# A change to a kernel

A Trainium2 kernel in raw Bass. Each change is traced through the code before it is run; then its result is given, and at the end why.

## The inputs

From the reference program:

~~~python
D_MODEL = 1024
BATCH = 1
SEQ = 256
DEPTH = 4
N_MIXERS = 3
RET_HEADS = 4
RET_DK = D_MODEL // RET_HEADS
RET_DV = 2 * RET_DK
RET_CHUNK = 128
GN_EPS = 1e-5
LRU_WIDTH = (5 * D_MODEL) // 4
LRU_BLOCKS = 10
LRU_BLOCK_DIM = LRU_WIDTH // LRU_BLOCKS
CONV_WIDTH = 4
LRU_C = 8.0
MLA_HEADS = 8
MLA_NOPE = 128
MLA_ROPE = 64
MLA_V = 128
MLA_Q_RANK = 384
MLA_KV_RANK = 256
ATTN_BLOCK = 128
D_FF = 4 * D_MODEL
ROPE_BASE = 10000.0
LN_EPS = 1e-5
RMS_EPS = 1e-6
ALPHA = (2.0 * DEPTH) ** 0.25
BETA = (8.0 * DEPTH) ** -0.25
N_RET = (DEPTH + 2) // 3
N_LRU = (DEPTH + 1) // 3
N_MLA = DEPTH // 3
DEPTH_2 = 1
GRID_W = 64
DILATED_GROUPS = ((128, 1), (512, 4), (2048, 16))
N_GROUPS_A = len(DILATED_GROUPS)
HEADS_PER_GROUP_A = 8
HEAD_DIM_A = 64
N_HEADS_A = N_GROUPS_A * HEADS_PER_GROUP_A
GROUP_WIDTH_A = HEADS_PER_GROUP_A * HEAD_DIM_A
A_QKV_WIDTH = 3 * N_HEADS_A * HEAD_DIM_A
BAND_BLK = 64
N_HEADS_B = 8
N_KV_B = 2
GQA_GROUP_B = N_HEADS_B // N_KV_B
HEAD_DIM_B = 128
def setup_inputs(seed=0):
    out = dict(first_inputs(seed))
    for name, value in second_inputs(seed + 1).items():
        if name != "x":
            out[name + "_2"] = value
    return out
def setup_inputs(seed=0):
    import zlib
    import numpy as np
    out = dict(_drawn_inputs(seed))
    spreads = {}
    factors = {'ret_gn_g': 8.0,
     'lru_conv_b': 8.0,
     'lru_b_a': 8.0,
     'lru_b_x': 8.0,
     'mla_q_norm': 8.0,
     'mla_kv_norm': 8.0,
     'mla_w_uq': 3.061,
     'mix_norm_2': 6.994,
     'b_gate_2': 8.0,
     'q_norm_2': 8.0,
     'k_norm_2': 8.0,
     'ffn2_norm_2': 2.87}
    for name, (base, spread) in spreads.items():
        noise = np.random.default_rng([zlib.crc32(name.encode()), seed]).standard_normal(out[name].shape)
        drawn = base * np.exp(spread * noise) if base else spread * noise
        out[name] = __import__('jax').numpy.asarray(drawn.astype(out[name].dtype))
    for name, factor in factors.items():
        out[name] = (out[name] * factor).astype(out[name].dtype)
    return out
~~~

## The kernel

This version passes the check below. Parts that the changes do not touch are left out, as marked.

~~~python
from contextlib import ExitStack
import numpy as np
import concourse.bass as bass
from concourse import mybir
from concourse.alu_op_type import AluOpType as ALU
F32 = mybir.dt.float32
F32R = mybir.dt.float32r
I32 = mybir.dt.int32
ACT = mybir.ActivationFunctionType
AX_X = mybir.AxisListType.X
P = 128
D = 1024
S = 256
TT = S // P
KD = D // P
RET_ORDER = ("v0", "q0", "q1", "k0", "k1", "g0", "v1", "v2", "g1", "o0", "v3", "g2", "o1", "g3", "o2", "o3")
DEPTH = 4
# ... lines 18 to 22 left out
MLA_H, MLA_Q, MLA_KV, MLA_ROPE = 8, 384, 256, 64
# ... lines 24 to 28 left out
A_G, A_H, A_HD = 3, 8, 64
# ... lines 30 to 35 left out
C_ID = 0
C_RT = C_ID + P
C_AX = C_RT + P
C_INV = C_AX + 2 * TT * 64
C_KEEP = C_INV + 2
# ... lines 41 to 57 left out
    for layer in range(DEPTH):
# ... lines 59 to 74 left out
def program(nc, x, positions, slabs, consts, vecs1, vecs2, gains, qk_gain, rel_bias, out):
    WIDTH, FIRST = slab_widths()
# ... lines 77 to 79 left out
    with ctx:
        def sb(name, shape, dt=F32, where=ctx):
            return where.enter_context(nc.sbuf_tensor(name, shape, dt))
# ... lines 83 to 90 left out
        cst = sb("cst", [P, C_KEEP])
# ... lines 92 to 97 left out
        mv = sb("mv", [P, TT, 2])
# ... lines 99 to 111 left out
        ar = ExitStack()
# ... lines 113 to 123 left out
        ar = ExitStack()
# ... lines 125 to 142 left out
        ar = ExitStack()
# ... lines 144 to 148 left out
        ar = ExitStack()
# ... lines 150 to 157 left out
        ar.close()
        ar = ExitStack()
        m_qn = sb("m_qn", [P, MLA_H, S], F32, ar)
        m_qr = sb("m_qr", [P, MLA_H // 2, S], F32, ar)
        m_kn = sb("m_kn", [P, MLA_H, S], F32, ar)
# ... lines 163 to 187 stand in the diff
        ar = ExitStack()
        g_first = sb("g_first", [P, D], F32, ar)
        ar.close()
        oa_hi = sb("oa_hi", [P, 4, S], F32R, two)
        oa_lo = sb("oa_lo", [P, 4, S], F32R, two)
        ar = ExitStack()
        a_qk = [sb("a_qk0", [P, 4 * A_G, S], F32, ar)]
        ar.close()
        ar = ExitStack()
        hn = sb("hn", [P, TT, D], F32, ar)
        ar.close()
        b_x = sb("b_x", [P, TT, 1536], F32, two)
        ar = ExitStack()
# ... lines 201 to 205 left out
        ar = ExitStack()
# ... lines 207 to 215 left out
        ar = ExitStack()
# ... lines 217 to 219 left out
        er = ExitStack()
# ... lines 221 to 249 left out
        slab_used = sem("slab_used")
        bank_full = [sem(f"bank_full{i}") for i in range(4)]
# ... lines 252 to 305 left out
        qr_done = sem("qr_done")
# ... lines 307 to 325 left out
        mrg_lo_ready = sem("mrg_lo_ready")
        out_stored = sem("out_stored")
# ... lines 328 to 333 stand in the diff
        def take(*key, slot=None, times=1):
            if slot is None:
                slot = turn_of[0] % 4
                turn_of[0] += 1
            ticket[key] = (slot, uses[slot])
            uses[slot] += times
# ... lines 340 to 346 left out
        for g in range(A_G):
            take("bias", g)
        for layer in range(DEPTH):
# ... lines 350 to 382 left out
            elif layer % 3 == 1:
# ... lines 384 to 389 left out
            else:
                for s in range(2):
                    for t in range(TT):
                        take("c", s, t)
# ... lines 394 to 414 stand in the diff
            take_transposes(2 * layer + 1)
# ... lines 416 to 419 left out
            take("ffn", 0, slot, slot=slot, times=FFN_B)
# ... lines 421 to 431 stand in the diff
                    take("as", hd + 1, g)
            if hd in BESIDE_A:
                take(*BESIDE_A[hd][0])
            for g in range(A_G):
# ... lines 436 to 444 left out
        for hd in range(B_H):
# ... lines 446 to 459 left out
        def psum(*key):
            return bank[ticket[key][0]]
        def full(*key):
            slot, n = ticket[key]
            return bank_full[slot], n + 1
        def read(*key):
            slot, n = ticket[key]
            return bank_read[slot], n + 1
        def read_sem(*key):
            return bank_read[ticket[key][0]]
        released = {}
# ... lines 471 to 475 left out
        def by_down(slab_list, n):
# ... lines 477 to 480 left out
            released[slab_list[-1]] = (acc_full, 2 * acc_number(n) + 2)
        for layer in range(DEPTH):
            g0 = FIRST["mix", layer]
            if layer % 3 == 0:
                for i in range(4):
                    released[ret_slab(layer, "qk"[i // 2] + str(i % 2))] = full("qk", layer, 2 * i + 1)
                    released[ret_slab(layer, f"g{i}")] = full("g", layer, 2 * i + 1)
                    released[ret_slab(layer, f"v{i}")] = full("v", layer, i, 1)
                by_down([ret_slab(layer, f"o{i}") for i in range(4)], 2 * layer)
            elif layer % 3 == 1:
                for i in range(5):
                    released[g0 + i + (i > 2)] = full("lin", 2 * i + 1)
                released[g0 + 3] = full("ri", LRU_N - 1)
                by_down([g0 + 6 + i for i in range(3)], 2 * layer)
# ... lines 495 to 501 stand in the diff
            for b in range(MLP_B):
                s1, n1 = full("mlp", layer, 1)
                released[g0 if b == 0 else g0 + 2 * b - 1] = (s1, n1 + b)
                released[g0 + 2 + 2 * b if b < MLP_B - 1 else g0 + 2 * MLP_B - 1] = \
                    (down_done, (MLP_B - 1) * layer + b + 1) if b < MLP_B - 1 \
                    else (acc_full, 2 * acc_number(2 * layer + 1) + 2)
        for f in range(2):
            g0 = FIRST["ffn", f]
            for b in range(FFN_B):
                s1, n1 = full("ffn", f, 1)
                released[g0 if b == 0 else g0 + 2 * b - 1] = (s1, n1 + b)
                released[g0 + 2 + 2 * b if b < FFN_B - 1 else g0 + 2 * FFN_B - 1] = \
                    (ffn_down, (FFN_B - 1) * f + b + 1) if b < FFN_B - 1 \
                    else (acc_full, 2 * acc_number(2 * DEPTH + 1 + 2 * f) + 2)
        g0 = FIRST["hybrid"]
# ... lines 517 to 528 left out
        N_LN = 2 * DEPTH
        N_NORMS = N_LN + 4
        TR_AFTER = {n: n + 1 for n in range(N_LN - 1)}
        TR_AFTER.update({N_LN: N_LN, N_LN + 1: N_LN + 1, N_LN + 2: N_LN + 2})
        def normed_count(n, t):
            if n in (N_LN - 1, N_LN):
                return 2 * (N_LN - 1) + 2 * t + (n - N_LN + 1) + 1
            return 2 * n + t + 1
        AFTER_NORM = {}
        for layer in range(DEPTH):
            AFTER_NORM[2 * layer] = FIRST["mlp", layer]
            AFTER_NORM[2 * layer + 1] = FIRST["mix", layer + 1] if layer + 1 < DEPTH else FIRST["ffn", 0]
        AFTER_NORM.update({N_LN: None, N_LN + 1: FIRST["hybrid"], N_LN + 2: FIRST["ffn", 1], N_LN + 3: N_SLABS})
        HALVED = {}
        for f in range(2):
# ... lines 544 to 551 stand in the diff
        def gains_count(n):
            return 32 * (n + 1) if n < N_LN - 1 else 32 * N_LN + 16 if n == N_LN - 1 else 32 * N_LN + 16 * (n - N_LN + 1)
        block = ctx.enter_context(nc.Block())
        @block.sync
        def _(sp):
# ... lines 557 to 561 left out
            sp.dma_start(cst[:, :], consts[:, 0:C_KEEP]).then_inc(ident_loaded, 16)
# ... lines 563 to 591 left out
        def _(pool):
# ... lines 593 to 598 left out
            for n in range(N_NORMS):
# ... lines 600 to 617 left out
                if n == N_LN + 2:
                    pool.wait_ge(bias_stored, 16)
                    for hd in range(A_H):
                        if hd == 0:
                            pool.wait_ge(ht_hi_ready, 4 * (N_LN + 2))
                        if hd >= 2:
                            pool.wait_ge(*read("as", hd - 2, A_G - 1))
# ... lines 625 to 627 left out
                for g in BEFORE_NORM.get(n, []) + [AFTER_NORM[n]]:
# ... lines 629 to 638 left out
                    nc.gpsimd.tensor_tensor(w_lo[slot][:, half:], raw[slot][:, half:],
                                            w_hi[slot][:, half:].bitcast(F32), ALU.subtract).then_inc(lo_ready, 1)
        @block.tensor
        def _(pe):
            down_count = [0]
            def wait_free(*key):
                slot, n = ticket[key]
                if n > 0:
                    pe.wait_ge(bank_read[slot], n)
            def need(g):
                pe.wait_ge(lo_ready, g + 1)
# ... lines 650 to 653 left out
            def up_pair(key, g, offsets, kn, kstep, xhi, xlo, i0=0):
                s = g % 2
                wait_free(*key)
                for j, off in enumerate(offsets):
                    for k in range(kn):
                        if xhi is ht_hi:
                            need_ht(k)
                        a = k * kstep + off
                        m = up(psum(*key)[:, j * S:(j + 1) * S], w_hi[s][:, a:a + P], w_lo[s][:, a:a + P],
                               xhi[:, i0 + k, :], xlo[:, i0 + k, :], k == 0, k == kn - 1)
                m.then_inc(bank_full[ticket[key][0]], 1)
            def tokens(key, g, t, width, kn, kstep, off, xhi, xlo, i0=0):
                s = g % 2
                wait_free(*key)
                o = psum(*key)[:, 0:width]
                c = slice(t * P, (t + 1) * P)
                for k in range(kn):
                    if xhi is ht_hi:
                        need_ht(k, [t])
                    a = k * kstep + off
                    nc.tensor.matmul(o, xhi[:, i0 + k, c], w_hi[s][:, a:a + width], start=k == 0, stop=False)
                    nc.tensor.matmul(o, xhi[:, i0 + k, c], w_lo[s][:, a:a + width], start=False, stop=False)
                    m = nc.tensor.matmul(o, xlo[:, i0 + k, c], w_hi[s][:, a:a + width], start=False,
                                         stop=k == kn - 1)
                m.then_inc(bank_full[ticket[key][0]], 1)
# ... lines 679 to 697 left out
            def down_end(n, first, done, a, b, a_ahead=0, b_ahead=None):
                ga, kna, ahi, alo, ia, a_ready = a
                gb, knb, bhi, blo, ib, b_ready = b
                if b_ahead is None:
                    b_ahead = knb // 2
                a_ready()
                if first:
                    acc_free(n, 0)
                part(0, ga, ahi, alo, ia, range(kna), first)
                if first:
                    acc_free(n, 1)
                if a_ahead:
                    m = part(1, ga, ahi, alo, ia, range(a_ahead), first)
                    if a_ahead == kna:
                        m.then_inc(done, 1)
                b_ready()
                part(0, gb, bhi, blo, ib, range(knb), last=True, halves=(0,)).then_inc(acc_half, 1)
                part(0, gb, bhi, blo, ib, range(knb), last=True, halves=(1,)).then_inc(acc_full, 1)
                if a_ahead < kna:
                    part(1, ga, ahi, alo, ia, range(a_ahead, kna), first and a_ahead == 0).then_inc(done, 1)
                part(1, gb, bhi, blo, ib, range(knb), last=True, halves=(0,)).then_inc(acc_half, 1)
                n = N_LN if n == N_LN - 1 else n
                if n not in TR_AFTER:
                    part(1, gb, bhi, blo, ib, range(knb), last=True, halves=(1,)).then_inc(acc_full, 1)
                    return
                if b_ahead < knb:
                    part(1, gb, bhi, blo, ib, range(b_ahead), halves=(1,))
                    transposes(n, 0)
                    part(1, gb, bhi, blo, ib, range(b_ahead, knb), last=True, halves=(1,)).then_inc(acc_full, 1)
                else:
                    part(1, gb, bhi, blo, ib, range(knb), last=True, halves=(1,)).then_inc(acc_full, 1)
                    transposes(n, 0)
                transposes(n, 1)
            def transposes(n, t):
                source = h if n is None or n < N_LN else hn
                tr = 0 if n is None else TR_AFTER[n]
                for half in range(2):
# ... lines 735 to 742 left out
                    m.then_inc(bank_full[ticket[key][0]], 1)
# ... lines 744 to 750 left out
            def retention(layer):
# ... lines 752 to 764 left out
                def score(hd):
# ... lines 766 to 772 left out
                    m.then_inc(bank_full[ticket[key][0]], 1)
                def scores_values(hd):
                    pe.wait_ge(*read("sc", layer, hd))
                    for t in range(TT):
# ... lines 777 to 783 left out
                        m.then_inc(bank_full[ticket[key][0]], 1)
                def rows_transposed(hd):
                    for t in range(TT):
# ... lines 787 to 792 left out
                        m.then_inc(bank_full[ticket[key][0]], 1)
# ... lines 794 to 826 left out
            def lru(layer):
# ... lines 828 to 837 left out
                for n in range(LRU_N):
# ... lines 839 to 845 left out
                    m.then_inc(bank_full[ticket[key][0]], 1)
# ... lines 847 to 855 left out
            def mla(layer):
# ... lines 857 to 864 left out
                for i in range(3):
# ... lines 866 to 872 left out
                    m.then_inc(bank_full[ticket[key][0]], 1)
                key = ("rot", 0)
                wait_free(*key)
                pe.wait_ge(*read("ct", 2))
# ... lines 877 to 904 stand in the diff
                        m = nc.tensor.matmul(dst, m_qr[:, hd // 2, q0:q0 + P], m_kr[:, hd % 2, 0:keys],
                                             start=False, stop=True)
# ... lines 907 to 920 stand in the diff
                    for i in range(3):
                        m = nc.tensor.transpose(psum(*key)[:, i * P:(i + 1) * P],
                                                m_p[hd % 2][:, i * P:(i + 1) * P], ident)
# ... lines 924 to 929 stand in the diff
                    ob = psum("mo", hd // 2)
                    nc.tensor.matmul(ob[:, o:o + S], m_v[:, 0, hd * P:(hd + 1) * P], pt[:, 0:S],
                                     start=True, stop=False)
                    m = nc.tensor.matmul(ob[:, o + P:o + S], m_v[:, 1, hd * P:(hd + 1) * P], pt[:, S:S + P],
                                         start=False, stop=True)
                    if hd % 2 == 1:
                        m.then_inc(bank_full[ticket["mo", hd // 2][0]], 1)
                def heads_ready(i):
# ... lines 938 to 944 stand in the diff
                n0 = ticket["mlp", layer, 0][1]
                n1 = ticket["mlp", layer, 1][1]
                par = g0 % 2
                def hidden(b, count, slot):
                    pe.wait_ge(lo_ready, count)
                    for i, n in ((0, n0), (1, n1)):
# ... lines 951 to 958 left out
                        m.then_inc(bank_full[i], 1)
# ... lines 960 to 976 left out
            def ffn(f):
# ... lines 978 to 981 left out
                def hidden(b, count, slot):
                    pe.wait_ge(lo_half, b + (FFN_B * f + 1))
                    for i, n in ((0, n0), (1, n1)):
# ... lines 985 to 994 left out
                        m.then_inc(bank_full[i], 1)
# ... lines 996 to 1013 left out
            def hybrid():
# ... lines 1015 to 1020 left out
                def values_a(i, t):
                    need(g0 + AV_SLAB[i])
                    tokens(("av", i, t), g0 + AV_SLAB[i], t, 512, KD, 512, 0, ht_hi, ht_lo)
                def rows_b(s, t):
                    need(g0 + 9 + s)
                    tokens(("b", s, t), g0 + 9 + s, t, 512, KD, 512, 0, ht_hi, ht_lo)
                def gates(i):
                    need(g0 + 12 + i // 2)
                    c = i % 2 * 256
                    up_pair(("gt", i), g0 + 12 + i // 2, (c, c + P), KD, 512, ht_hi, ht_lo)
                def beside(hd, i):
                    if hd in BESIDE_A:
                        kind, *which = BESIDE_A[hd][i]
# ... lines 1034 to 1042 stand in the diff
                    r = slice(64 * (hd % 2), 64 * (hd % 2) + 64)
                    if hd == 4:
                        for u in range(6):
                            pe.wait_ge(*read("aq", 1, u))
                    for g in range(A_G):
# ... lines 1048 to 1050 left out
                        for t in range(TT):
                            m = nc.tensor.matmul(psum(*key)[:, t * S:(t + 1) * S],
                                                 a_qk[hd // 4][r, c, t * P:(t + 1) * P],
# ... lines 1054 to 1059 stand in the diff
                for hd in range(A_H):
                    if hd + 1 < A_H:
                        score(hd + 1)
                    beside(hd, 0)
                    pe.wait_ge(a_prob, hd + 1)
                    for g in range(A_G):
# ... lines 1066 to 1072 left out
                        m.then_inc(bank_full[ticket[key][0]], 1)
# ... lines 1074 to 1086 left out
                    m.then_inc(bank_full[ticket[key][0]], 1)
                for i in range(4):
                    gates(i)
                for i in range(5):
# ... lines 1091 to 1098 left out
                    m.then_inc(bank_full[ticket[key][0]], 1)
                for i in range(5):
                    pe.wait_ge(*read("bt", i))
                def score_b(hd):
# ... lines 1103 to 1107 left out
                    m.then_inc(bank_full[ticket[key][0]], 1)
                score_b(0)
                for hd in range(B_H):
# ... lines 1111 to 1122 left out
                    m.then_inc(bank_full[ticket[key][0]], 1)
# ... lines 1124 to 1131 left out
                    if hd % 2 == 1:
                        m.then_inc(bank_full[ticket["bo", hd // 2][0]], 1)
# ... lines 1134 to 1154 left out
            for i, (src, n) in enumerate(((vrow1, V_ONE), (vrow2, V_TWO))):
                wait_free("vec", i)
                nc.tensor.transpose(psum("vec", i)[:, 0:n], src[:, :], cst[0:n, C_ID:C_ID + n])\
                    .then_inc(bank_full[ticket["vec", i][0]], 1)
            pe.wait_ge(set_up, 3)
            for g in range(A_G):
                wait_free("bias", g)
                nc.tensor.matmul(psum("bias", g)[0:A_H, :], tab[:, g * A_H:(g + 1) * A_H],
                                 hot[0:N_BUCKETS + 1, g, :], start=True, stop=True)\
                    .then_inc(bank_full[ticket["bias", g][0]], 1)
# ... lines 1165 to 1171 left out
        def _(act):
# ... lines 1173 to 1178 left out
            def split(g, i=0, width=None):
# ... lines 1180 to 1184 left out
                if g in HALVED or g in POOLED:
# ... lines 1186 to 1188 left out
                    nc.scalar.activation(w_hi[slot][:, half:], raw[slot][:, half:], ACT.Copy).then_inc(hi_ready, 1)
                else:
                    nc.scalar.activation(w_hi[slot][:, 0:w], raw[slot][:, 0:w], ACT.Copy).then_inc(hi_ready, 1)
            def split_one():
                g = split_next[0]
                if g < N_SLABS:
                    split(g)
                split_next[0] += 1
            def copy_bank(key, dst, width=512):
                act.wait_ge(*full(*key))
                nc.scalar.activation(dst, psum(*key)[:, 0:width], ACT.Copy).then_inc(read_sem(*key), 1)
            def pair(ap):
                return ap[:, :].rearrange("p (a s) -> p a s", a=2)
# ... lines 1202 to 1235 left out
            def retention(layer):
# ... lines 1237 to 1252 left out
                def gated_hi(hd):
                    for t in range(TT):
                        act.wait_ge(*read("yt", layer, hd, t))
                        if hd >= 2 and t == 0:
                            act.wait_ge(*released[ret_slab(layer, f"o{hd - 2}")])
# ... lines 1258 to 1282 left out
            def lru(layer):
                g0 = FIRST["mix", layer]
                def conv_hi(n):
# ... lines 1286 to 1288 left out
                    nc.scalar.activation(lu_hi[:, n % 6, :], lru_u[:, n, :], ACT.Copy).then_inc(u_hi, 1)
# ... lines 1290 to 1338 left out
                def gated_hi(i):
                    a, b = LRU_GROUPS[i]
                    act.wait_ge(y_done, i + 1)
                    if i == 1:
                        act.wait_ge(*released[g0 + 6])
                    c = 4 if i == 2 else 0
                    nc.scalar.activation(lu_hi[:, c:c + b - a, :], lru_u[:, a:b, :], ACT.Copy).then_inc(y_hi, 1)
# ... lines 1346 to 1359 left out
            def mla(layer):
# ... lines 1361 to 1376 left out
                    nc.scalar.activation(m_ss[:, t, 1:2], m_ss[:, t, 1:2], ACT.Sqrt, bias=eps[:, 1:2],
                                         scale=1.0 / MLA_KV).then_inc(c_std, 1)
# ... lines 1379 to 1390 stand in the diff
                    act.wait_ge(m_max, hd + 1)
                    for i, (a, b) in enumerate(((0, P), (P, 384))):
                        ins = nc.scalar.activation(m_p[hd % 2][:, a:b], m_p[hd % 2][:, a:b], ACT.Exp,
                                                   bias=m_nm[:, hd % 2, i:i + 1],
                                                   accum_out=m_sum[:, hd % 2, i:i + 1])
# ... lines 1396 to 1413 stand in the diff
                def square(b, slot=0):
# ... lines 1415 to 1426 left out
            def ffn(f):
# ... lines 1428 to 1430 left out
                def silu(b):
                    act.wait_ge(bank_full[0], b + (n0 + 1))
                    nc.scalar.activation(ffn_s[:, :, :], pair(bank[0]), ACT.Silu).then_inc(bank_read[0], 1)
                def value_hi(b, slot=0):
                    act.wait_ge(bank_read[1], b + (n1 + 1))
                    nc.scalar.activation(ffn_hi[slot][:, :, :], ffn_v[:, :, :], ACT.Copy).then_inc(ffn_hi_done, 1)
# ... lines 1437 to 1449 left out
            def hybrid():
# ... lines 1451 to 1459 left out
                def values_a(i, t):
                    key = ("av", i, t)
                    if i == 1:
                        copy_bank(key, a_v[:, t, 2, :])
                    else:
                        act.wait_ge(*full(*key))
                        c = 256 * (i // 2)
                        nc.scalar.activation(a_v[:, t, 0:2, c:c + 256], pair(psum(*key)), ACT.Copy)\
                            .then_inc(read_sem(*key), 1)
# ... lines 1469 to 1478 left out
                def beside(hd, i):
                    if hd in BESIDE_A:
                        kind, *which = BESIDE_A[hd][i]
                        {"aq": rows_a, "av": values_a, "b": rows_b}[kind](*which)
                for u in range(6):
# ... lines 1484 to 1493 stand in the diff
                        rows = a_p[hd % 2][:, t, :, :]
# ... lines 1495 to 1501 stand in the diff
                    beside(hd, 0)
                    for g in range(A_G):
                        copy_bank(("at", hd, g), a_pt[:, g, :])
                    if hd > 0:
                        split_one()
                    beside(hd, 1)
# ... lines 1508 to 1510 left out
                    nc.scalar.activation(oa_hi[r:r + 64, hd // 2, ::-1], psum(*key)[r:r + 64, 0:S], ACT.Copy)\
# ... lines 1512 to 1607 left out
        def _(dve):
# ... lines 1609 to 1614 left out
            def split(g, i=0):
# ... lines 1616 to 1618 left out
                if g in HALVED:
                    half = SLAB // 2
                    dve.wait_ge(hi_half, i + HALVED[g])
                    nc.vector.tensor_tensor(w_lo[slot][:, 0:half], raw[slot][:, 0:half],
                                            w_hi[slot][:, 0:half].bitcast(F32), ALU.subtract).then_inc(lo_half, 1)
                    dve.wait_ge(hi_ready, i * 2 + (g + 1))
                    nc.vector.tensor_tensor(w_lo[slot][:, half:], raw[slot][:, half:],
                                            w_hi[slot][:, half:].bitcast(F32), ALU.subtract).then_inc(lo_ready, 1)
                else:
                    dve.wait_ge(hi_ready, i * 2 + (g + 1))
                    nc.vector.tensor_tensor(w_lo[slot][:, 0:w], raw[slot][:, 0:w], w_hi[slot][:, 0:w].bitcast(F32),
                                            ALU.subtract).then_inc(lo_ready, 1)
            def split_one():
                g = split_next[0]
                if g < N_SLABS and g not in BY_POOL:
                    split(g)
                split_next[0] += 1
            def pair(ap):
                return ap[:, :].rearrange("p (a s) -> p a s", a=2)
# ... lines 1638 to 1649 left out
            def norm_tile(n, t, before=None):
# ... lines 1651 to 1670 left out
                if n < N_LN:
                    link(ins)
                    nc.vector.bn_aggr(mv[:, t, :], st6[:, :, :].rearrange("p a b -> p (a b)")).then_inc(var_ready, 1)
# ... lines 1674 to 1700 left out
            def retention(layer):
# ... lines 1702 to 1739 left out
                def group_norm(hd):
                    for t in range(TT):
# ... lines 1742 to 1749 left out
                        nc.vector.tensor_scalar(ret_y[:, t, :], psum(*key)[:, :], gmv[:, 0:1], grs[:, 0:1],
                                                ALU.subtract, ALU.mult).then_inc(read_sem(*key), 1)
# ... lines 1752 to 1781 left out
            def lru(layer):
# ... lines 1783 to 1797 left out
                def conv_lo(n):
                    dve.wait_ge(u_hi, n + 1)
                    nc.vector.tensor_tensor(lu_lo[:, n % 6, :], lru_u[:, n, :], lu_hi[:, n % 6, :].bitcast(F32),
                                            ALU.subtract).then_inc(u_lo, 1)
# ... lines 1802 to 1844 left out
                def gated_lo(i):
# ... lines 1846 to 1849 left out
                    nc.vector.tensor_tensor(lu_lo[:, c, :], lru_u[:, a:b, :], lu_hi[:, c, :].bitcast(F32),
                                            ALU.subtract).then_inc(y_lo, 1)
# ... lines 1852 to 1863 left out
            def mla(layer):
# ... lines 1865 to 1886 left out
                nc.vector.tensor_tensor(m_xc[:, 0, :], m_x[:, 0, :], mla_cos[:, :], ALU.mult).then_inc(kx_done, 1)
                dve.wait_ge(c_hi, 1)
                nc.vector.tensor_tensor(m_clo[:, :, :], m_cv[:, :, :], m_chi[:, :, :].bitcast(F32), ALU.subtract)\
# ... lines 1890 to 1892 left out
                key = ("rot", 0)
                dve.wait_ge(*full(*key))
                nc.vector.tensor_tensor(m_xs[:, 0, :], psum(*key)[:, 0:S], mla_sin[:, :], ALU.mult)\
# ... lines 1896 to 1898 left out
                for i in range(2):
                    r = slice(64 * i, 64 * i + 64)
                    ins = nc.vector.tensor_tensor(m_kr[r, i, :], m_xc[r, 0, :], m_xs[r, 0, :], ALU.add)
# ... lines 1902 to 1909 stand in the diff
                    dve.wait_ge(*full(*key))
                    nc.vector.tensor_tensor(m_xs[:, :, :], pair(psum(*key)), twice(mla_sin), ALU.mult)\
# ... lines 1912 to 1918 stand in the diff
                    dve.wait_ge(*full(*key))
                    if hd >= 2:
# ... lines 1921 to 1934 left out
                masked(0)
                for hd in range(MLA_H):
# ... lines 1937 to 1947 stand in the diff
                n0 = ticket["mlp", layer, 0][1]
                n1 = ticket["mlp", layer, 1][1]
                base = MLP_B * layer
                def relu(b):
                    for i, n in ((0, n0), (1, n1)):
                        dve.wait_ge(bank_full[i], b + (n + 1))
                        nc.vector.tensor_scalar(mlp_r[:, 2 * i:2 * i + 2, :], pair(bank[i]), 0.0, None, ALU.max)\
# ... lines 1955 to 1959 left out
                def low(b, slot=0):
                    dve.wait_ge(mid_hi, b + (base + 1))
                    dve.wait_ge(relu_done, b + (base + 1))
                    nc.vector.tensor_tensor(mlp_lo[slot][:, :, :], mlp_sq[:, :, :], mlp_hi[slot][:, :, :].bitcast(F32),
                                            ALU.subtract).then_inc(mid_lo, 1)
# ... lines 1965 to 1978 left out
            def ffn(f):
# ... lines 1980 to 1983 left out
                def value(b):
                    dve.wait_ge(bank_full[1], b + (n1 + 1))
# ... lines 1986 to 1988 left out
                def low(b, slot=0):
                    dve.wait_ge(ffn_hi_done, b + (base + 1))
                    nc.vector.tensor_tensor(ffn_lo[slot][:, :, :], ffn_v[:, :, :], ffn_hi[slot][:, :, :].bitcast(F32),
                                            ALU.subtract).then_inc(ffn_lo_done, 1)
# ... lines 1993 to 2002 left out
                dve.wait_ge(ffn_lo_done, base + FFN_B - 1)
                value(FFN_B - 1)
# ... lines 2005 to 2011 stand in the diff
                    if hd >= 2:
                        dve.wait_ge(*full("at", hd - 2, A_G - 1))
                    dve.wait_ge(bias_loaded[hd % 2], 16 * (hd // 2 + 1))
                    for g in range(A_G):
# ... lines 2016 to 2019 left out
                        nc.vector.tensor_tensor(p[:, :, g, :], pair(psum(*key)), window, ALU.add)\
                            .then_inc(read_sem(*key), 1)
                    for g in range(A_G):
# ... lines 2023 to 2025 left out
                def normed(hd):
# ... lines 2027 to 2029 left out
                    for t in range(TT):
                        ins = nc.vector.tensor_scalar(p[:, t, :, :], p[:, t, :, :], a_rec[:, hd % 2, t:t + 1], None,
# ... lines 2032 to 2037 stand in the diff
                    normed(hd)
                    if hd > 0:
# ... lines 2040 to 2043 left out
                    nc.vector.tensor_tensor(oa_lo[r, hd // 2, ::-1], psum(*key)[r, 0:S],
                                            oa_hi[r, hd // 2, ::-1].bitcast(F32), ALU.subtract)\
# ... lines 2046 to 2203 left out
    for hd in range(RET_H):
# ... lines 2205 to 2233 left out
    for layer in range(DEPTH):
# ... lines 2235 to 2289 left out
~~~

## The check

Each version is built for the chip and then run in the instruction-level simulator with its race detector on. The run must end, and the outputs must be finite and agree with the reference within bounds. A version can fail by a data race, a semaphore race, a deadlock, NaN or inf, wrong values, a read of memory that it has not written, or a refusal by the build. The simulator fills memory that was never written with NaN and refuses most reads of bytes that still belong to an earlier tile.

## Change 1, to the kernel above

~~~diff
--- before.py
+++ after.py
@@ -163,25 +163,29 @@
         m_kr = sb("m_kr", [P, 2, S], F32, ar)
         m_v = sb("m_v", [P, TT, MLA_H * P], F32, ar)
         er = ExitStack()
+        mo_hi = [None, sb("mo_hi1", [P, 4, S], F32R, er)]
+        mo_lo = [None, sb("mo_lo1", [P, 4, S], F32R, er)]
+        er.close()
+        m_chi = sb("m_chi", [P, 5, S], F32R, ar)
+        m_clo = sb("m_clo", [P, 5, S], F32R, ar)
+        m_xc = sb("m_xc", [P, 2, S], F32, ar)
+        m_xs = sb("m_xs", [P, 2, S], F32, ar)
+        er = ExitStack()
         m_c = sb("m_c", [P, TT, 704], F32, er)
         m_kp = sb("m_kp", [P, TT, P], F32, er)
         m_junk = sb("m_junk", [P, MLA_Q], F32, er)
         m_ss = sb("m_ss", [P, TT, 2], F32, er)
         m_rs = sb("m_rs", [P, TT, 2], F32, er)
         m_cv = sb("m_cv", [P, 5, S], F32, er)
-        m_chi = sb("m_chi", [P, 5, S], F32R, er)
-        m_clo = sb("m_clo", [P, 5, S], F32R, er)
-        m_x = sb("m_x", [P, 2, S], F32, er)
-        m_xc = sb("m_xc", [P, 2, S], F32, er)
-        m_xs = sb("m_xs", [P, 2, S], F32, er)
+        m_x = sb("m_x", [P, 1, S], F32, er)
         er.close()
         m_p = [sb(f"m_p{i}", [P, 384], F32, ar) for i in range(2)]
         m_pt = [sb(f"m_pt{i}", [P, 384], F32, ar) for i in range(2)]
         m_nm = sb("m_nm", [P, 2, 2], F32, ar)
         m_sum = sb("m_sum", [P, 2, 2], F32, ar)
         m_rec = sb("m_rec", [P, 2, 2], F32, ar)
-        mo_hi = sb("mo_hi", [P, MLA_H, S], F32R, ar)
-        mo_lo = sb("mo_lo", [P, MLA_H, S], F32R, ar)
+        mo_hi[0] = sb("mo_hi0", [P, 4, S], F32R, ar)
+        mo_lo[0] = sb("mo_lo0", [P, 4, S], F32R, ar)
         ar.close()
         one.close()
         two = ExitStack()
@@ -328,6 +332,7 @@
         BESIDE_A = {hd: [("aq", 1, 2 * hd), ("aq", 1, 2 * hd + 1)] for hd in range(3)}
         BESIDE_A[3] = [("av", 2, t) for t in range(TT)]
         BESIDE_A.update({4 + s: [("b", s, t) for t in range(TT)] for s in range(3)})
+        BESIDE_M = {0: [("qn", 2)], 1: [("qr", 1)], 2: [("rot", 2), ("qn", 3)], 3: [("mv", 0, 1), ("mv", 1, 1)]}
         uses = [0] * 4
         ticket = {}
         turn_of = [0]
@@ -394,21 +399,20 @@
                 for i in range(3):
                     take("ct", i)
                 take("rot", 0)
-                for s in range(2):
-                    take("qn", 2 * s)
-                    take("qn", 2 * s + 1)
-                    take("qr", s)
-                for s in range(2):
-                    take("rot", 1 + s)
+                take("qn", 0)
+                take("qn", 1)
+                take("qr", 0)
+                take("rot", 1)
                 for i in range(4):
                     take("kn", i)
                 take("ms", 0)
                 for t in range(TT):
-                    for i in range(2):
-                        take("mv", t, i)
+                    take("mv", t, 0)
                 for hd in range(MLA_H):
                     if hd + 1 < MLA_H:
                         take("ms", hd + 1)
+                    for key in BESIDE_M.get(hd, []):
+                        take(*key)
                     take("mt", hd)
                     if hd % 2 == 0:
                         take("mo", hd // 2)
@@ -421,11 +425,11 @@
         take_transposes(2 * DEPTH + 1)
         for u in range(6):
             take("aq", 0, u)
+        for g in range(A_G):
+            take("as", 0, g)
         for i in range(2):
             for t in range(TT):
                 take("av", i, t)
-        for g in range(A_G):
-            take("as", 0, g)
         for hd in range(A_H):
             if hd + 1 < A_H:
                 for g in range(A_G):
@@ -495,7 +499,8 @@
             else:
                 for i in range(2):
                     released[g0 + i] = full("c", i, 1)
-                    released[g0 + 2 + i] = full("qr", i)
+                released[g0 + 2] = full("qr", 0)
+                released[g0 + 3] = full("qn", 3)
                 released[g0 + 4] = full("mv", 1, 1)
                 by_down([g0 + 5, g0 + 6], 2 * layer)
             g0 = FIRST["mlp", layer]
@@ -544,8 +549,8 @@
             for b in range(FFN_B):
                 HALVED[FIRST["ffn", f] + (0 if b == 0 else 2 * b - 1)] = FFN_B * f + b + 1
         BEFORE_NORM = {2 * layer: [FIRST["mix", layer] + i for i in slabs_in_stage]
-                       for layer, slabs_in_stage in ((1, (4,)), (2, (5, 6)))}
-        BEFORE_NORM[N_LN + 2] = [FIRST["hybrid"] + i for i in (16, 17)]
+                       for layer, slabs_in_stage in ((1, (4, 6)), (2, (5, 6)))}
+        BEFORE_NORM[N_LN + 2] = [FIRST["hybrid"] + i for i in (14, 15, 16, 17)]
         BY_POOL = sorted(g for v in BEFORE_NORM.values() for g in v) + [g for g in AFTER_NORM.values()
                                                                         if g is not None and g < N_SLABS]
         POOLED = {g: i + 1 for i, g in enumerate(g for g in sorted(BY_POOL) if g not in HALVED)}
@@ -877,28 +882,46 @@
                 nc.tensor.matmul(psum(*key)[:, 0:S], cst[:, C_RT:C_RT + P], m_x[:, 0, :], start=True, stop=True)\
                     .then_inc(bank_full[ticket[key][0]], 1)
                 pe.wait_ge(c_lo, 1)
-                for s in range(2):
-                    need(g0 + 2 + s)
-                    for i in range(2):
-                        up_pair(("qn", 2 * s + i), g0 + 2 + s, (i * 256, i * 256 + P), 3, 768, m_chi, m_clo)
-                    up_pair(("qr", s), g0 + 2 + s, (512, 512 + P), 3, 768, m_chi, m_clo)
-                for s in range(2):
-                    key = ("rot", 1 + s)
-                    wait_free(*key)
-                    pe.wait_ge(*read("qr", s))
-                    nc.tensor.matmul(psum(*key)[:, :], cst[:, C_RT:C_RT + P],
-                                     m_qr[:, 2 * s:2 * s + 2, :].rearrange("p a s -> p (a s)"),
-                                     start=True, stop=True).then_inc(bank_full[ticket[key][0]], 1)
+                def beside(kind, *which):
+                    if kind == "qn":
+                        i, = which
+                        need(g0 + 2 + i // 2)
+                        c = i % 2 * 256
+                        up_pair(("qn", i), g0 + 2 + i // 2, (c, c + P), 3, 768, m_chi, m_clo)
+                    elif kind == "qr":
+                        s, = which
+                        need(g0 + 2 + s)
+                        up_pair(("qr", s), g0 + 2 + s, (512, 512 + P), 3, 768, m_chi, m_clo)
+                    elif kind == "rot":
+                        i, = which
+                        key = ("rot", i)
+                        wait_free(*key)
+                        pe.wait_ge(*read("qr", i - 1))
+                        nc.tensor.matmul(psum(*key)[:, :], cst[:, C_RT:C_RT + P],
+                                         m_qr[:, 2 * i - 2:2 * i, :].rearrange("p a s -> p (a s)"),
+                                         start=True, stop=True).then_inc(bank_full[ticket[key][0]], 1)
+                    else:
+                        t, i = which
+                        tokens(("mv", t, i), g0 + 4, t, 512, 2, 2048, 1024 + 512 * i, m_chi, m_clo, 3)
+                beside("qn", 0)
+                beside("qn", 1)
+                beside("qr", 0)
+                beside("rot", 1)
                 need(g0 + 4)
                 for i in range(4):
                     up_pair(("kn", i), g0 + 4, (i * 256, i * 256 + P), 2, 2048, m_chi, m_clo, 3)
-                pe.wait_ge(qr_done, 3)
+                pe.wait_ge(qr_done, 2)
                 for i in range(4):
+                    pe.wait_ge(*read("kn", i))
+                for i in range(2):
                     pe.wait_ge(*read("qn", i))
-                    pe.wait_ge(*read("kn", i))
                 def score(hd):
                     key = ("ms", hd)
                     wait_free(*key)
+                    if hd == 4:
+                        pe.wait_ge(qr_done, 3)
+                    if hd >= 4:
+                        pe.wait_ge(*read("qn", hd // 2))
                     for o, q0, keys in ((0, 0, P), (P, P, S)):
                         dst = psum(*key)[:, o:o + keys]
                         nc.tensor.matmul(dst, m_qn[:, hd, q0:q0 + P], m_kn[:, hd, 0:keys], start=True, stop=False)
@@ -907,14 +930,12 @@
                     m.then_inc(bank_full[ticket[key][0]], 1)
                 score(0)
                 for t in range(TT):
-                    for i in range(2):
-                        tokens(("mv", t, i), g0 + 4, t, 512, 2, 2048, 1024 + 512 * i, m_chi, m_clo, 3)
-                for t in range(TT):
-                    for i in range(2):
-                        pe.wait_ge(*read("mv", t, i))
+                    beside("mv", t, 0)
                 for hd in range(MLA_H):
                     if hd + 1 < MLA_H:
                         score(hd + 1)
+                    for key in BESIDE_M.get(hd, []):
+                        beside(*key)
                     key = ("mt", hd)
                     wait_free(*key)
                     pe.wait_ge(m_prob, hd + 1)
@@ -924,6 +945,9 @@
                     m.then_inc(bank_full[ticket[key][0]], 1)
                     if hd % 2 == 0:
                         wait_free("mo", hd // 2)
+                    if hd % 4 == 0:
+                        for t in range(TT):
+                            pe.wait_ge(*read("mv", t, hd // 4))
                     pe.wait_ge(*read("mt", hd))
                     o = (hd % 2) * S
                     pt = m_pt[hd % 2]
@@ -938,7 +962,7 @@
                     need(g0 + 5 + i)
                     for p in range(2):
                         pe.wait_ge(*read("mo", 2 * i + p))
-                down_end(2 * layer, True, slab_used, *((g0 + 5 + i, 4, mo_hi, mo_lo, 4 * i, lambda i=i: heads_ready(i))
+                down_end(2 * layer, True, slab_used, *((g0 + 5 + i, 4, mo_hi[i], mo_lo[i], 0, lambda i=i: heads_ready(i))
                                                        for i in range(2)))
             def mlp(layer):
                 g0 = FIRST["mlp", layer]
@@ -1034,9 +1058,6 @@
                         {"aq": rows_a, "av": values_a, "b": rows_b}[kind](*which)
                 for u in range(6):
                     rows_a(0, u)
-                for i in range(2):
-                    for t in range(TT):
-                        values_a(i, t)
                 for u in range(6):
                     pe.wait_ge(*read("aq", 0, u))
                 def score(hd):
@@ -1054,6 +1075,9 @@
                                                  a_qk[hd // 4][r, 2 * A_G + c, :], start=True, stop=True)
                         m.then_inc(bank_full[ticket[key][0]], 1)
                 score(0)
+                for i in range(2):
+                    for t in range(TT):
+                        values_a(i, t)
                 for i in range(2):
                     for t in range(TT):
                         pe.wait_ge(*read("av", i, t))
@@ -1379,12 +1403,20 @@
                 act.wait_ge(*read("ct", 2))
                 nc.scalar.activation(m_chi[:, :, :], m_cv[:, :, :], ACT.Copy).then_inc(c_hi, 1)
                 split_one()
-                for s in range(2):
-                    for i in range(2):
-                        copy_bank(("qn", 2 * s + i), m_qn[:, 4 * s + 2 * i:4 * s + 2 * i + 2, :]
-                                  .rearrange("p a s -> p (a s)"))
-                    copy_bank(("qr", s), m_qr[:, 2 * s:2 * s + 2, :].rearrange("p a s -> p (a s)"))
-                    split_one()
+                def beside(kind, *which):
+                    if kind == "qn":
+                        i, = which
+                        copy_bank(("qn", i), m_qn[:, 2 * i:2 * i + 2, :].rearrange("p a s -> p (a s)"))
+                    elif kind == "qr":
+                        s, = which
+                        copy_bank(("qr", s), m_qr[:, 2 * s:2 * s + 2, :].rearrange("p a s -> p (a s)"))
+                    elif kind == "mv":
+                        t, i = which
+                        copy_bank(("mv", t, i), m_v[:, t, 512 * i:512 * i + 512])
+                beside("qn", 0)
+                beside("qn", 1)
+                beside("qr", 0)
+                split_one()
                 for i in range(4):
                     copy_bank(("kn", i), m_kn[:, 2 * i:2 * i + 2, :].rearrange("p a s -> p (a s)"))
                 def exps(hd):
@@ -1396,18 +1428,19 @@
                     ins.then_inc(m_exp, 1)
                 exps(0)
                 for t in range(TT):
-                    for i in range(2):
-                        copy_bank(("mv", t, i), m_v[:, t, 512 * i:512 * i + 512])
+                    beside("mv", t, 0)
                 for hd in range(MLA_H):
+                    for key in BESIDE_M.get(hd, []):
+                        beside(*key)
                     if hd + 1 < MLA_H:
                         exps(hd + 1)
-                    if hd == 2:
+                    if hd in (4, 6):
                         split_one()
                     copy_bank(("mt", hd), m_pt[hd % 2][:, :], 384)
                     if hd % 2 == 1:
                         key = ("mo", hd // 2)
                         act.wait_ge(*full(*key))
-                        nc.scalar.activation(mo_hi[:, hd - 1:hd + 1, :], pair(psum(*key)), ACT.Copy)\
+                        nc.scalar.activation(mo_hi[hd // 4][:, hd % 4 - 1:hd % 4 + 1, :], pair(psum(*key)), ACT.Copy)\
                             .then_inc(mo_hi_ready, 1)
             def mlp(layer):
                 g0 = FIRST["mlp", layer]
@@ -1484,10 +1517,6 @@
                     rows_a(0, u)
                     if u % 2 == 1:
                         split_one()
-                for i in range(2):
-                    for t in range(TT):
-                        values_a(i, t)
-                    split_one()
                 def exps(hd):
                     act.wait_ge(a_max, hd + 1)
                     for t in range(TT):
@@ -1495,7 +1524,12 @@
                         ins = nc.scalar.activation(rows, rows, ACT.Exp, bias=a_nm[:, hd % 2, t:t + 1],
                                                    accum_out=a_sum[:, hd % 2, t:t + 1])
                     ins.then_inc(a_exp, 1)
-                exps(0)
+                for i in range(2):
+                    for t in range(TT):
+                        values_a(i, t)
+                    split_one()
+                    if i == 0:
+                        exps(0)
                 for hd in range(A_H):
                     if hd + 1 < A_H:
                         exps(hd + 1)
@@ -1902,8 +1936,7 @@
                 ins.then_inc(qr_done, 1)
                 split_one()
                 split_one()
-                split_one()
-                for s in range(2):
+                def rotated(s):
                     key = ("rot", 1 + s)
                     q = m_qr[:, 2 * s:2 * s + 2, :]
                     dve.wait_ge(qr_done, 1 + s)
@@ -1912,7 +1945,7 @@
                         .then_inc(read_sem(*key), 1)
                     link(nc.vector.tensor_tensor(m_xc[:, :, :], q, twice(mla_cos), ALU.mult))
                     nc.vector.tensor_tensor(q, m_xc[:, :, :], m_xs[:, :, :], ALU.add).then_inc(qr_done, 1)
-                split_one()
+                rotated(0)
                 def masked(hd):
                     key = ("ms", hd)
                     p = m_p[hd % 2]
@@ -1937,11 +1970,16 @@
                     if hd + 1 < MLA_H:
                         masked(hd + 1)
                     normed(hd)
+                    if hd == 2:
+                        rotated(1)
+                    if hd == 5 or hd == 6:
+                        split_one()
                     if hd % 2 == 1:
                         key = ("mo", hd // 2)
                         dve.wait_ge(mo_hi_ready, hd // 2 + 1)
-                        nc.vector.tensor_tensor(mo_lo[:, hd - 1:hd + 1, :], pair(psum(*key)),
-                                                mo_hi[:, hd - 1:hd + 1, :].bitcast(F32), ALU.subtract)\
+                        nc.vector.tensor_tensor(mo_lo[hd // 4][:, hd % 4 - 1:hd % 4 + 1, :], pair(psum(*key)),
+                                                mo_hi[hd // 4][:, hd % 4 - 1:hd % 4 + 1, :].bitcast(F32),
+                                                ALU.subtract)\
                             .then_inc(read_sem(*key), 1)
             def mlp(layer):
                 g0 = FIRST["mlp", layer]
@@ -2005,7 +2043,7 @@
                 split_one()
                 low(FFN_B - 1, 1)
             def hybrid():
-                for s in range(5):
+                for s in range(3):
                     split_one()
                 def biased(hd):
                     p = a_p[hd % 2]
@@ -2032,6 +2070,8 @@
                                                       ALU.mult)
                     ins.then_inc(a_prob, 1)
                 biased(0)
+                split_one()
+                split_one()
                 for hd in range(A_H):
                     if hd + 1 < A_H:
                         biased(hd + 1)
~~~

### Trace

1. The hunks in order.
 - SBUF: `mo_hi`/`mo_lo` become two halves. Half 1 lies under `m_chi`/`m_clo`, half 0 over the old `er` scratch. `m_chi`, `m_clo`, `m_xc`, `m_xs` move to `ar`, and `m_x` shrinks to one slot.
 - `BESIDE_M` is added. The MLA `take` order now spreads `qn 2`, `qr 1`, `rot 2`, `qn 3`, `mv 0 1`, `mv 1 1` into heads 0 to 3.
 - Hybrid takes `as 0` before `av`.
 - `released` for slabs g0+2 and g0+3 becomes `qr 0` and `qn 3`.
 - `BEFORE_NORM` gains mix slab 6 and hybrid slabs 14, 15.
 - PE `mla`: `beside`, the `qr_done` waits, and the `mv` and `qn` read waits move. `down_end` uses `mo_hi[i]` at index 0.
 - PE hybrid: `values_a` moves after `score(0)`.
 - ACT `mla`: `beside`, splits at heads 4 and 6, `mo_hi[hd // 4]`.
 - ACT hybrid: `exps(0)` moves between value groups.
 - DVE `mla`: `rotated(s)`, splits moved, `mo_lo[hd // 4]`. DVE hybrid: splits moved around `biased(0)`.

2. SBUF overlay. `mo_hi1` and `mo_lo1` are 4*256*4 = 4096 B each, 8192 B together. They cover `m_chi` (5120 B) and the first 3072 B of `m_clo`. Can ACT write `mo_hi1` while PE still reads `m_chi`? The last reader is `mv 1 1`, issued at head 3. `mo_hi[1]` is first written at hd 5, behind `act.wait_ge(*full("mo", 2))`. That increment sits on a later matmul, and the Trainium skill (TensorE page) states that matmuls start and complete in program order. DVE's `mo_lo[1]` follows `mo_hi_ready >= 3`. This overlay is ordered.

3. Half 0. The `er` scratch is 5632+1024+1536+16+16+5120+1024 = 14368 B; the later overlay is 3072+3072+48+8192 = 14384 B. Space shrinks against the former 29728 B: 14336+14384 = 28720 B. `mo_hi0` falls on `m_cv`, read by ACT for `m_chi` and by DVE for `m_clo`. PE waits `c_lo` before `qn 0`, and `mo 0` is full long after that. `m_x` is used only as `m_x[:, 0, :]` on the printed lines, so one slot covers them. `m_xc`/`m_xs` are still used after `m_p` is first written, because `rotated(1)` runs at hd 2, and they now sit outside the overlay.

4. Ticket order against PE order. Taken: `ct 0..2`, `rot 0`, `qn 0`, `qn 1`, `qr 0`, `rot 1`, `kn 0..3`, `ms 0`, `mv 0 0`, `mv 1 0`, then per head `ms hd+1`, the `BESIDE_M` keys, `mt hd`, and `mo` on even heads. PE issues the same order: `score(hd + 1)`, `beside`, `wait_free` for `mt`, then `wait_free("mo", ...)`. No mismatch.

5. Is any bank asked for again while its holder waits on a later PE instruction? `slot = turn_of[0] % 4` gives every key the next bank, and all these takes leave `slot` at None. Counting with `ct 0` as 0:
 - `ct` 0-2, `rot 0` 3, `qn 0` 4, `qn 1` 5, `qr 0` 6, `rot 1` 7, `kn` 8-11, `ms 0` 12, `mv 0 0` 13, `mv 1 0` 14.
 - Head 0: `ms 1` 15, `qn 2` 16, `mt 0` 17, `mo 0` 18.
 - Head 1: `ms 2` 19, `qr 1` 20, `mt 1` 21.
 - Head 2: `ms 3` 22, `rot 2` 23, `qn 3` 24, `mt 2` 25, `mo 1` 26.
 - Head 3: `ms 4` 27, `mv 0 1` 28, `mv 1 1` 29, `mt 3` 30.

 `mo` is held across two heads: its full increment comes only `if hd % 2 == 1`, and DVE's read increment comes after that.

6. Pair 0. `mo 0` is 18 (bank 2 relative). In head 1 the uses are 19, 20, 21 in banks 3, 0, 1, none of them bank 2. `ms 3` (22) is bank 2 and waits for `mo 0` to be read, which DVE does at the end of head 1 after `masked(2)` and `normed(1)`. Neither needs `ms 3`. Pair 0 proceeds.

7. Head 2. `rot 2` (23) follows `ms 2` (19), read by `masked(2)`. `qn 3` (24) follows `qr 1` (20), copied by ACT in head 1. `mt 2` (25) follows `mt 1`. `mo 1` (26) follows `ms 3` (22), read by `masked(3)`. `rotated(1)` runs after `normed(2)` and needs `qr_done >= 2` and `rot 2` full, both available. It brings `qr_done` to 3, which `score(4)` awaits. Head 2 completes.

8. Head 3. `ms 4` (27) follows `rot 2`. `mv 0 1` (28) follows `qn 3`. `mv 1 1` (29) follows `mt 2`. `mt 3` is 30, and 30 - 26 = 4, so it is in the bank of `mo 1`. PE executes `wait_free("mt", 3)`: `pe.wait_ge(bank_read[slot], n)`, where n includes the use taken by `mo 1`.

9. Who raises that count? Only DVE's `mo_lo` subtract for `mo 1`, through `.then_inc(read_sem(*key), 1)`, after `mo_hi_ready >= 2`. ACT gives that after `full("mo", 1)`. PE increments it on the head 3 product `if hd % 2 == 1`, which stands after the `mt 3` transposes in PE program order and also behind `read("mt", 3)`. Each use gives one read increment, and ACT's copy of `mo` increments `mo_hi_ready` instead, so no spare increment lifts the count. PE therefore waits on itself through ACT and DVE.

10. Does an unseen take shift this? The MLA branch is printed in full through the diff from `ct` to `mo`, and the starting offset cancels in the difference of 4. The former order, with no keys beside, put `mt 3` two places after `mo 1`.

11. Remaining places. The hybrid takes `as 0` ahead of `av`, and PE's `score(0)` precedes `values_a` likewise. `released` for g0+3 names `qn 3`, the last use of that slab in the new order. The left-out slab waits for the added `BEFORE_NORM` entries are not traceable, and none of them decides.

12. Weighing: the overlays and orders close. The bank cycle at head 3 of layer 2 holds on every schedule, before any output of that layer. The forecast is a hang, with PE blocked on the `bank_read` of the bank that `mo 1` holds.

Verdict before the run: it deadlocks (chance of passing: 3 in 100).

### Result

The version deadlocked.

~~~text
DeadlockException: Deadlock detected!
simulate(): machine quiescent with 14 timeline(s) still parked — deadlock:
  Core 0: ACT waits for PE, PE waits for ACT.
  The program has branches, so an instruction said to be still to come may never run.
  Core 0: ACT is stuck at I-10806 (Activation, kernel.py:1223): bank_full3 (Sem112) is 29 and must be >= 31. PE I-4203 (Matmult, kernel.py:943) would add 1, but comes 3 instructions after I-4200, where PE is stuck; 50 more instructions would add to it.
  Core 0: PE is stuck at I-4200 (EventSemaphore, just before kernel.py:943): bank_read3 (Sem116) is 29 and must be >= 30. ACT I-10806 (Activation, kernel.py:1223) would add 1, but ACT is stuck at it; 50 more instructions would add to it.
  Core 0: PL is stuck at I-331 (TensorTensor, kernel.py:639): pool_half (Sem128) is 6 and must be >= 7. ACT
~~~

## Trying a fix

Steps 8 and 9 found this fault: PE, parked at kernel.py:943 with `bank_read3` 29 of 30, is `wait_free("mt", 3)`; ACT wants `bank_full3` at 31, reading 29, for its `mt 3` copy. `mo 1` owes both missing counts. The PL line is cut. A repair must shorten the distance.

~~~diff
--- before.py
+++ after.py
@@ -333,5 +333,5 @@
         BESIDE_A[3] = [("av", 2, t) for t in range(TT)]
         BESIDE_A.update({4 + s: [("b", s, t) for t in range(TT)] for s in range(3)})
-        BESIDE_M = {0: [("qn", 2)], 1: [("qr", 1)], 2: [("rot", 2), ("qn", 3)], 3: [("mv", 0, 1), ("mv", 1, 1)]}
+        BESIDE_M = {0: [("qn", 2)], 1: [("qr", 1)], 2: [("rot", 2), ("qn", 3), ("mv", 0, 1)], 3: [("mv", 1, 1)]}
         uses = [0] * 4
         ticket = {}
~~~

The table drives takes, PE and ACT alike. `mv 0 1` becomes 25, `mt 2` 26, `mo 1` 27, and `mt 3` stays 30, three places on. `mt 2` now follows `ms 3`, read by `masked(3)`, and `mo 1` follows `rot 2`, read by `rotated(1)`; neither needs a later PE product. `ms 5` meets `mo 1` only after its product. Later numbers are unchanged. The new slab order and overlays after this point, partly in left-out lines, remain the risk. Chance of passing: 84 in 100.

The patched version passed the check.

The run confirms that the patch cures the fault: `mt 3` lies three places after `mo 1`. It was not run on a chip. Given up is only the place of `mv 0 1`, beside head 3, now beside head 2. "`mo 1` owes both missing counts" is inexact: ACT's 31 also needs the full increment of `mt 3` itself. "must shorten" is too strong, as `take` also accepts a `slot`.

## Why change 1 failed

The rule comes from the code: `wait_free` makes PE wait until every earlier use of a bank has been read, and a key with no slot takes the next bank in turn. Before the change no key stood beside the heads, so `mt` of heads 1, 3 and 5 came two places after the open `mo`. With one `ms` between them, each of these heads has room for one key more, not two; head 7 has no `ms` between them.

A chip would hang too: the Trainium skill's page on debugging hangs lists unsatisfiable semaphore waits as a cause of hangs.

The trace in hindsight. The forecast was right, and by the real cause. Steps 5 and 8 decided it with the distance of four, and step 9 closed the cycle; these hold.

Step 6's claim that pair 0 proceeds agrees with where the run stopped. Step 11 set the unseen slab waits aside, although they rested on left-out lines; the patched version passed with the new slab order, so they hid no second fault in that run. The overlays of steps 2 and 3 passed in it as well.

To carry over. When takes are inserted between the take of a bank that stays open and the instruction that fills it, count the takes in turn: the fourth one after it lands in the same bank, and if PE must issue it before the fill, PE waits on itself.
